# A change to a kernel

A Trainium2 kernel in raw Bass. Each change is traced through the code before it is run; then its result is given, and at the end why.

## The inputs

From the reference program:

~~~python
D_MODEL = 1024
BATCH = 1
SEQ = 512
DEPTH = 2
NORM_EPS = 1e-6
D_FF = 2816
FFN_RES_SCALE = 0.5
A_HEADS = 8
A_HEAD_DIM = 64
A_PATTERNS = ((128, 1), (512, 4), (2048, 16))
A_BLOCK = 128
B_HEADS = 4
B_HEAD_DIM = 128
B_CONV = 4
B_CHUNK = 64
C_D_INNER = 2 * D_MODEL
C_HEAD_DIM = 64
C_HEADS = C_D_INNER // C_HEAD_DIM
C_GROUPS = 4
C_STATE = 128
C_CONV = 4
C_CHUNK = 64
A_WIDTH = A_HEADS * A_HEAD_DIM
B_WIDTH = B_HEADS * B_HEAD_DIM
EVEN_IN = 3 * A_WIDTH + 4 * B_WIDTH + 2 * B_HEADS
C_XBC = C_D_INNER + 2 * C_GROUPS * C_STATE
ODD_IN = C_D_INNER + C_XBC + C_HEADS
N_EVEN = (DEPTH + 1) // 2
N_ODD = DEPTH // 2
HEAD_DIM = 64
FOX_HEADS = 6
DIFF_HEADS = 4
DIFF_QK_DIM = 32
DIFF_V_DIM = 64
DSA_HEADS = 6
DSA_KV_DIM = 64
IDX_HEADS = 4
IDX_DIM = 64
DSA_TOPK = 256
ROPE_THETA = 500000.0
ROPE_FRACTION = 4
Q_BLOCK = 128
FFN_HIDDEN = -(-8 * D_MODEL // (3 * 256)) * 256
MIX_WIDTH = FOX_HEADS * HEAD_DIM + DIFF_HEADS * DIFF_V_DIM + DSA_HEADS * HEAD_DIM
def setup_inputs(seed=0):
    out = dict(first_inputs(seed))
    for name, value in second_inputs(seed + 1).items():
        if name != "x":
            out[name + "_2"] = value
    return out
def setup_inputs(seed=0):
    import zlib
    import numpy as np
    out = dict(_drawn_inputs(seed))
    spreads = {}
    factors = {'odd_conv_b': 3.718,
     'attn_norm_2': 8.0,
     'fox_qn_2': 8.0,
     'fox_kn_2': 8.0,
     'diff_qn_2': 8.0,
     'diff_kn_2': 8.0,
     'diff_lq1_2': 4.202,
     'diff_lk1_2': 4.935,
     'diff_lq2_2': 8.0,
     'diff_lk2_2': 8.0,
     'diff_subln_2': 8.0,
     'dsa_qn_2': 8.0,
     'dsa_kn_2': 8.0,
     'ffn_norm_2': 8.0}
    for name, (base, spread) in spreads.items():
        noise = np.random.default_rng([zlib.crc32(name.encode()), seed]).standard_normal(out[name].shape)
        drawn = base * np.exp(spread * noise) if base else spread * noise
        out[name] = jnp.asarray(drawn.astype(out[name].dtype))
    for name, factor in factors.items():
        out[name] = (out[name] * factor).astype(out[name].dtype)
    return out
~~~

## The kernel

This version passes the check below. Parts that the changes do not touch are left out, as marked.

~~~python
import numpy as np
from contextlib import ExitStack
import concourse.bass as bass
from concourse import mybir
from concourse.alu_op_type import AluOpType as ALU
ACT = mybir.ActivationFunctionType
F32 = mybir.dt.float32
F32R = mybir.dt.float32r
AX = mybir.AxisListType.X
P = 128
S = 512
D = 1024
# ... lines 13 to 30 left out
class Idle:
    def step(self, *args, **kw):
        return self
    matmul = transpose = activation = copy = mul = tensor_tensor = tensor_scalar = tensor_copy = step
    scalar_tensor_tensor = reciprocal = tensor_reduce = tensor_tensor_reduce = step
    max = match_replace = dma_start = then_inc = step
class Engine:
# ... lines 38 to 41 left out
    def wait_ge(self, *step):
        if self.sems is None:
            return
        name, value = self.book[step]
# ... lines 46 to 48 left out
    def up(self, *step, also=(), by=1):
        name = step[0]
        self.count[name] = self.count.get(name, 0) + by
        for s in (step, *also):
# ... lines 53 to 55 left out
    def same(self, *step, of):
        self.book[step] = self.book[of]
    def along(self, g, *name, pace=1):
        self.beside.append([g, name, pace, 0])
    def advance(self, k=1):
        for _ in range(k):
            for line in list(self.beside):
                g, name, pace, _ = line
                line[3] += pace
                while line[3] >= 1:
                    line[3] -= 1
                    if next(g, 0) is None:
                        continue
                    self.beside.remove(line)
                    self.ended.add(name)
                    break
    def finish(self, *name):
        while self.beside and (not name or name not in self.ended):
            self.advance()
class Ring:
    def __init__(self, items):
        self.items, self.n = list(items), 0
    def next(self):
        self.n += 1
        return self.items[(self.n - 1) % len(self.items)]
class Mem:
    def __init__(self, nc, ctx, a, out):
# ... lines 83 to 101 left out
        self.XF = self.listed((self.XH, self.XL))
# ... lines 103 to 154 left out
def by_rows(w, nk, c0, n):
    kg = held_groups(nk, n)[0]
    return [(w[k0 * P:(k0 + kg) * P, c0:c0 + n], kg, n) for k0 in range(0, nk, kg)]
def by_cols(w, nk, c0, n):
    return [(w[k0 * P:(k0 + 4) * P, c:c + 256], 4, 256) for c in range(c0, c0 + n, 256) for k0 in range(0, nk, 4)]
PIECES = ((Q_IQ, 324), (Q_DQ, 512), (Q_DV, 256), (Q_FV, 390), (Q_FQ, 384), (Q_FK, 384), (Q_SQ, 512))
def stage_table(a):
# ... lines 162 to 184 left out
    for l in range(2):
        w, tiles = a["w_in_2"][l], []
        for c0, n in PIECES:
            tiles += by_rows(w, 8, c0, n)
# ... lines 189 to 205 left out
def feed_act(q, M, y=0, steps=1):
    q.advance()
    split_hi(q, M, q.tile + 1 + AHEAD - y)
    q.tile += 1
    q.advance(steps - 1)
def feed_dve(q, M, y=0, steps=1):
    q.advance()
    split_lo(q, M, q.tile + 1 + AHEAD - y)
    q.tile += 1
    q.advance(steps - 1)
def feed_rows(feed, q, M, nk, n, hold=1, fine=False):
    kg, order = held_groups(nk, n, hold)
    for held in order:
        for y in range(len(held)):
            feed(q, M, y, 2 * kg if fine else 1)
def pe_cols(q, M, n, tag, f0, x, nk, ready, ring, freed, after=None, fine=False):
    bs = [M.take(("acc", n, tag, f0 + j), ring.next(), freed(f0 + j)) for j in range(2)]
    for k0 in range(0, nk, 4):
        q.advance()
        t = q.tile
        q.tile += 1
        wh, wl = M.weights(t)
        for j in range(2):
            b, old = bs[j]
            bank, f = M.banks[b][:, :], f0 + j
            if fine and j:
                q.advance()
            for k in range(k0, k0 + 4):
                q.wait_ge("w_lo", t)
                q.wait_ge(*ready(k))
                if k == 0 and old:
                    q.wait_ge(*old)
                js = slice(j * P, (j + 1) * P)
                q.e.matmul(bank, wh[:, k - k0, js], x[0][:, k, :], start=(k == 0), stop=False)
                q.e.matmul(bank, wh[:, k - k0, js], x[1][:, k, :], start=False, stop=False)
                mm = q.e.matmul(bank, wl[:, k - k0, js], x[0][:, k, :], start=False, stop=(k == nk - 1))
                if k == nk - 1:
                    mm.then_inc(*q.up("acc", n, tag, f, also=(("w_used", t),) if j else ()))
                elif k == k0 + 3 and j:
                    mm.then_inc(*q.up("acc", n, tag, f, "used", also=(("w_used", t),)))
            if k == nk - 1 and after:
                after(f)
def pe_rows(q, M, n, tag, x, nk, w, ready, ring, freed, hold=1, fine=False):
    bs = [M.take(("acc", n, tag, m), ring.next(), freed(m)) for m in range(4)]
    kg, order = held_groups(nk, w, hold)
    for held in order:
        ts = []
        for _ in held:
            if not fine:
                q.advance()
            ts.append(q.tile)
            q.tile += 1
        ks = [(k0 + y, y, t) for k0, t in zip(held, ts) for y in range(kg)]
        ends = held[-1] + kg == nk
        turns = [(m, z) for m in range(4) for z in ks] if ends else [(m, z) for z in ks for m in range(4)]
        for i, (m, (k, y, t)) in enumerate(turns):
            b, old = bs[m]
            if fine and i % 2 == 0:
                q.advance()
            bank, ms = M.banks[b][:, 0:w], slice(m * P, (m + 1) * P)
            wh, wl = M.weights(t)
            q.wait_ge("w_lo", t)
            q.wait_ge(*ready(k))
            if k == 0 and old:
                q.wait_ge(*old)
            q.e.matmul(bank, x[0][k][:, ms], wh[:, y, :], start=(k == 0), stop=False)
            q.e.matmul(bank, x[0][k][:, ms], wl[:, y, :], start=False, stop=False)
            mm = q.e.matmul(bank, x[1][k][:, ms], wh[:, y, :], start=False, stop=(k == nk - 1))
            used = (("w_used", t),) if m == 3 and y == kg - 1 else ()
            if k == nk - 1:
                mm.then_inc(*q.up("acc", n, tag, m, also=used))
            elif used:
                mm.then_inc(*q.up("acc", n, tag, m, "used", t, also=used))
def pe_turn(q, M, n, tag, src, ready, order, freed):
    bs = [M.take((tag, n, f), b, freed(f)) for f, b in order]
    for m in range(4):
        for (f, _), (b, old) in zip(order, bs):
            for step in ready(m):
                q.wait_ge(*step)
# ... lines 285 to 379 left out
def turned_pe(q, M, n, h):
# ... lines 381 to 383 left out
    for m in (2 * h, 2 * h + 1):
        for f in range(8):
# ... lines 386 to 389 left out
            c0 = f % 2 * 256 + m % 2 * P
            mm = q.e.transpose(M.banks[b][:, c0:c0 + P], xn_of(M, n)[:, m, f * P:(f + 1) * P], M.IDN)
# ... lines 392 to 441 left out
def out_pe(q, M, n, x, ready):
    nk, row = M.kinds[n]["nk"], M.kinds[n]["row"]
    freed = [lambda m, h=h: ("j_nb", n, m, h) if row is not None else (f"j_h{h}", n, m) for h in range(2)]
    pe_rows(q, M, n, "o0", x, nk, 512, ready, Ring(out_bank(0, m) for m in range(4)), freed[0])
# ... lines 446 to 473 left out
def out_act(q, M, n):
    nk = M.kinds[n]["nk"]
    feed_rows(feed_act, q, M, nk, 512)
    half0_act(q, M, n)
    for _ in range(nk // 2 - HOLD):
        feed_act(q, M)
    join_act(q, M, n)
def out_dve(q, M, n):
    nk = M.kinds[n]["nk"]
    feed_rows(feed_dve, q, M, nk, 512)
    half0_dve(q, M, n)
    for _ in range(nk // 2 - HOLD):
        feed_dve(q, M)
    join_dve(q, M, n)
def first_cols(q, M, n, x, specs, ring, freed, after=None):
# ... lines 489 to 547 left out
def ffn_pe(q, M, n):
    ring = Ring(range(8))
    first_cols(q, M, n, (M.XH, M.XL), [("g", 0), ("u", 0)], ring, lambda tag, f: ("f_silu" if tag == "g" else "f_mul", n, f))
    for j in range(2, NJ, 2):
        pe_cols(q, M, n, "g", j, (M.XH, M.XL), 8, x_ready(n), ring, lambda f: ("f_silu", n, f))
        pe_cols(q, M, n, "u", j, (M.XH, M.XL), 8, x_ready(n), ring, lambda f: ("f_mul", n, f))
    out_pe(q, M, n, M.listed(M.halves(0, NJ)), lambda k: ("f_lo", n, k))
def ffn_act(q, M, n):
    gh = M.halves(0, NJ)[0]
    for j in range(0, NJ, 2):
        for _ in range(4):
            feed_act(q, M)
# ... lines 560 to 568 left out
def ffn_dve(q, M, n):
    gh, gl = M.halves(0, NJ)
    for j in range(0, NJ, 2):
        for _ in range(4):
            feed_dve(q, M)
# ... lines 574 to 581 left out
def softplus_dve(q, x, t1, t2, t3, tag, n, ready):
    e = q.e
    for step in ready:
        q.wait_ge(*step)
# ... lines 586 to 619 left out
def conv_act(q, M, n, j, taps, bias, bufs):
    acc = bufs[j % 4]
    q.wait_ge("acc", n, "c", j)
    if j >= 4:
        q.wait_ge("c_out", n, j - 4)
    q.e.mul(acc, M.ps("acc", n, "c", j)[:, :], M.cp(taps + 4 * j + 3)).then_inc(*q.up("c_mul", n, j))
    q.wait_ge("c_tap", n, j, 0)
    kw = {} if bias is None else dict(bias=M.cp(bias + j))
    q.e.activation(acc, acc, ACT.Silu, **kw).then_inc(*q.up("c_act", n, j))
def conv_dve(q, M, n, j, taps, bufs):
    acc, x = bufs[j % 4], M.ps("acc", n, "c", j)
    for k in (2, 1, 0):
# ... lines 632 to 634 left out
        else:
            q.wait_ge("c_tap", n, j, k + 1)
        q.e.scalar_tensor_tensor(acc[:, s:S], x[:, 0:S - s], M.cp(taps + 4 * j + k), acc[:, s:S], ALU.mult,
                                 ALU.add).then_inc(*q.up("c_tap", n, j, k))
def conv_turn_pe(q, M, n, j, ring, also, bufs):
    freed = ("c_ev_d", n, j) if j % 2 else ("c_ev_a", n, j)
    b, old = M.take(("c_tp", n, j), ring.next(), freed)
    q.wait_ge("c_act", n, j)
    if old:
        q.wait_ge(*old)
    for c in range(4):
        mm = q.e.transpose(M.banks[b][:, c * P:(c + 1) * P], bufs[j % 4][:, c * P:(c + 1) * P], M.IDN)
    mm.then_inc(*q.up("c_tp", n, j, also=also))
def conv_evac_act(q, M, n, j, dst):
    if j % 2 == 0:
        q.wait_ge("c_tp", n, j)
        q.e.copy(dst, M.ps("c_tp", n, j).rearrange("p (c f) -> p c f", f=P)).then_inc(*q.up("c_ev_a", n, j))
def conv_evac_dve(q, M, n, j, dst):
    if j % 2:
        q.wait_ge("c_tp", n, j)
        q.e.tensor_copy(dst, M.ps("c_tp", n, j).rearrange("p (c f) -> p c f", f=P)).then_inc(*q.up("c_ev_d", n, j))
def in_line(q, units):
    begun, at = [], 0
    while at < len(units) or any(y is not None for y in begun[-5:]):
        ready = at < len(units) and all(name in q.ended for name in units[at]["needs"])
# ... lines 660 to 662 left out
def scores_pe(q, M, n, units, xs, rs):
    passes = [[] for _ in range(4)]
    for x in xs:
        u = units[x]
# ... lines 667 to 669 left out
        for step in u["ready"]:
            q.wait_ge(*step)
# ... lines 672 to 675 left out
        if u["add"]:
            left, right, step = u["add"]
            q.wait_ge(*step)
# ... lines 679 to 687 left out
def at_pe(q, M, n, units, bufs, rs, rt, ro):
    sb, tb = bufs
    for x, y3, y5 in in_line(q, units):
        if x is not None:
            u = units[x]
            if u["slot"] == 0:
                u["ob"] = M.take(("at_o", n, u["group"]), ro.next(), ("at_done", n, u["group"]))
            if u["slot"] % u["beside"] == 0:
                scores_pe(q, M, n, units, range(x, x + u["beside"]), rs)
        if y3 is not None:
            y, u = y3, units[y3]
            b, old = M.take(("at_t", n, y), rt.next(), ("at_xd" if y % 2 else "at_xa", n, y))
            q.wait_ge("at_e", n, y)
            if old:
                q.wait_ge(*old)
            for kb in range(u["i"] + 1):
                mm = q.e.transpose(M.banks[b][:, kb * P:(kb + 1) * P], sb[y % len(sb)][:, kb * P:(kb + 1) * P], M.IDN)
            mm.then_inc(*q.up("at_t", n, y))
        if y5 is not None:
            y, u = y5, units[y5]
            if u["slot"] == 0:
                o, old = u["ob"]
                if old:
                    q.wait_ge(*old)
            o = M.bank["at_o", n, u["group"]]
            for step in u["vready"]:
                q.wait_ge(*step)
            q.wait_ge("at_xd" if y % 2 else "at_xa", n, y)
            o0, wide = u["slot"] * 64, u["wide"]
            for kb in range(u["i"] + 1):
                mm = q.e.matmul(M.banks[o][:, o0:o0 + wide],
                                tb[y % len(tb)][:, kb * P:(kb + 1) * P], u["values"](kb, wide),
                                start=(kb == 0), stop=(kb == u["i"]))
            mm.then_inc(*q.up("at_v", n, y))
            if u["then"]:
                u["then"]["pe"](q)
        yield
def at_act(q, M, n, units, bufs):
    sb, tb = bufs
    for x, y3, y5 in in_line(q, units):
        if x is not None:
            u = units[x]
            W, c = (u["i"] + 1) * P, u["group"] % 3 * 8 + u["slot"]
            q.wait_ge("at_m", n, x)
            if u["group"] >= 3:
                q.wait_ge("at_done", n, u["group"] - 3)
            v = sb[x % len(sb)][:, 0:W]
            q.e.activation(v, v, ACT.Exp, bias=M.st_nm[:, c:c + 1], scale=-1.0,
                           accum_out=M.st_l[:, c:c + 1]).then_inc(*q.up("at_e", n, x))
        if y3 is not None and y3 % 2 == 0:
            y, w = y3, (units[y3]["i"] + 1) * P
            q.wait_ge("at_t", n, y)
            if y >= len(tb):
                q.wait_ge("at_v", n, y - len(tb))
            q.e.copy(tb[y % len(tb)][:, 0:w], M.ps("at_t", n, y)[:, 0:w]).then_inc(*q.up("at_xa", n, y))
        if y5 is not None and units[y5]["then"]:
            units[y5]["then"]["act"](q)
        yield
def at_dve(q, M, n, units, bufs):
    sb, tb = bufs
    for x, y3, y5 in in_line(q, units):
        if x is not None:
            u = units[x]
            W, c = (u["i"] + 1) * P, u["group"] % 3 * 8 + u["slot"]
            sv, bv, mask = sb[x % len(sb)][:, 0:W], M.ps("at_s", n, x)[:, 0:W], u["mask"]
            if u["chosen"]:
                q.wait_ge(*u["chosen"])
            if len(mask.shape) == 3:
                sv, bv = (v.rearrange("p (a b) -> p a b", b=P) for v in (sv, bv))
            q.wait_ge("at_s", n, x)
            if x >= len(sb):
                q.wait_ge("at_t", n, x - len(sb))
            if u["group"] >= 3:
                q.wait_ge("at_done", n, u["group"] - 3)
            q.e.tensor_tensor_reduce(sv, bv, mask, -1.0, 3e38, ALU.add, ALU.min,
                                     M.st_nm[:, c:c + 1]).then_inc(*q.up("at_m", n, x))
        if y3 is not None and y3 % 2:
            y, w = y3, (units[y3]["i"] + 1) * P
            q.wait_ge("at_t", n, y)
            if y >= len(tb):
                q.wait_ge("at_v", n, y - len(tb))
            q.e.tensor_copy(tb[y % len(tb)][:, 0:w], M.ps("at_t", n, y)[:, 0:w]).then_inc(*q.up("at_xd", n, y))
        if y5 is not None:
            y, u = y5, units[y5]
            if u["done"]:
                g, c, w = u["group"], u["group"] % 3 * 8, u["slot"] + 1
                bank, r = M.ps("at_o", n, g), M.st_r[:, c:c + w]
                q.wait_ge("at_e", n, y)
                q.e.reciprocal(r, M.st_l[:, c:c + w]).then_inc(*q.up("at_r", n, g))
                q.wait_ge("at_v", n, y)
                q.wait_ge("at_r", n, g)
                u["done"](q, n, g, bank, r)
            if u["then"]:
                u["then"]["dve"](q)
        yield
# ... lines 783 to 787 left out
        yield
def heads(x):
    return x.rearrange("p (h d) -> p h d", d=P)
def hd(x, h):
    return x[:, h * P:(h + 1) * P]
class Rule:
    def __init__(self, blocks):
        (self.KD, self.QDT, self.Dm, self.DT, self.Am, self.AT, self.KT, self.QT, self.Xi, self.XX, self.QK,
         self.junk) = blocks
        self.LT, self.Y, self.WT, self.VN = self.Dm, self.KT, self.QT, self.DT
class Even:
    def __init__(self, M):
        A, R, X = M.AR, M.ARr, M.X
        self.KE = A[:, 18944:18944 + E_N]
        self.QA = [R[:, y:y + 2048].rearrange("p (f s) -> p f s", s=S) for y in (0, 14336)]
        self.KA = [R[:, y:y + 2048].rearrange("p (f s) -> p f s", s=S) for y in (2048, 16384)]
        self.VA, self.ZB = (A[:, y:y + 2048].rearrange("p (m d) -> p m d", m=4) for y in (4096, 6144))
        self.QKV = A[:, 8192:14336].rearrange("p (c f) -> p c f", c=4)
        self.OA = A[:, 0:2048].rearrange("p (f s) -> p f s", s=S)
        self.OB = X[:, 6144:8192].rearrange("p (m d) -> p m d", m=4)
        at = (14336, 14848, 15360, 15872, 0, 512, 1024, 1536), (16384, 16896, 17408, 17920, 2048, 2560, 3072, 3584)
        self.O = [[R[:, y:y + S] for y in ys] for ys in at]
        M.small = M.SM0
        self.GT, self.GB = (M.sm(n).rearrange("p (m d) -> p m d", m=4) for n in (32, 16))
        self.GG, self.sa, self.sb, self.sc, self.ea4 = (M.sm(n) for n in (16, 16, 16, 16, 4))
        self.SQ = M.SC[:, 3584:4608]
        self.QS = M.sm(32)
        self.GC, self.EG, self.EL, self.EK, self.NB, self.OS = (M.sm(16) for _ in range(6))
        self.rules = (Rule([X[:, 512 * i:512 * (i + 1)] for i in range(11)] + [M.scr[3]]),
                      Rule([A[:, 2048 + 512 * i:2560 + 512 * i] for i in range(8)] + M.scr[0:3] + [M.scr[4]]))
        self.ST = M.scr[8]
        self.bufs = (M.scr[0:4], M.scr[4:7])
        self.conv = M.scr[7:9] + [M.WR[:, 0:512], M.WR[:, 512:1024]]
        self.GBf = self.GB.rearrange("p m d -> p (m d)")
    def ke(self, c, n=128):
        return self.KE[:, c:c + n]
    def lvl(self, n):
        return self.ke(E_LV + (n - 1) * P).unsqueeze(1).broadcast_to((P, 4, P))
    def units(self, n):
        out = []
        for i in range(4):
            W = (i + 1) * P
            def done(q, n, g, bank, r, i=i):
                v = self.OA[:, :, i * P:(i + 1) * P].rearrange("p f (h d) -> p f h d", d=64)
                r4 = r.rearrange("p (f h) -> p f h", h=2).unsqueeze(3).broadcast_to((P, 4, 2, 64))
                q.e.tensor_tensor(v, bank[:, :].rearrange("p (f h d) -> p f h d", h=2, d=64), r4,
                                  ALU.mult).then_inc(*q.up("at_done", n, g))
            for h in range(8):
                r0 = 64 * (h % 2)
                out.append(dict(i=i, group=i, slot=h, needs=(), beside=2, wide=128 if h < 7 else 64,
                                then=None, add=None, chosen=None,
                                q=[x[r0:r0 + 64, h // 2, i * P:(i + 1) * P] for x in self.QA],
                                k=lambda W, r0=r0, h=h: [x[r0:r0 + 64, h // 2, 0:W] for x in self.KA],
                                mask=self.ke(E_CM + 512 - W, W),
                                ready=[("qk_lo", n, "k", 3)],
                                vready=[("va_a", n, 2), ("va_d", n, 3)],
                                values=lambda kb, w, h=h: self.VA[:, kb, h * 64:h * 64 + w],
                                done=done if h == 7 else None))
        return out
def bc4(x, c):
# ... lines 848 to 854 stand in the diff
        yield
    yield
    q.wait_ge("nm_d", n, "eps")
    q.e.activation(E.QS, E.QS, ACT.Sqrt).then_inc(*q.up("nm_a", n, "rt"))
    yield
    for c in range(4):
        yield
def norms_dve(q, E, n):
    e, Q3 = q.e, E.QS.rearrange("p (c h) -> p c h", c=4)
    for c in range(4):
        yield
        q.wait_ge("nm_a", n, c)
        e.tensor_reduce(E.QS[:, c * 8:(c + 1) * 8], heads(E.SQ), AX, ALU.add).then_inc(*q.up("nm_d", n, "r", c))
        yield
    q.wait_ge("nm_d", n, "r", 3)
    e.tensor_scalar(E.QS, E.QS, 1.0, EPS, ALU.mult, ALU.add).then_inc(*q.up("nm_d", n, "eps"))
    yield
    yield
    q.wait_ge("nm_a", n, "rt")
    e.reciprocal(E.QS, E.QS).then_inc(*q.up("nm_d", n, "rec"))
    q.wait_ge("nm_d", n, "rec")
    e.tensor_scalar(Q3[:, :, 0:4], Q3[:, :, 0:4], float(P) ** -0.5, None, ALU.mult).then_inc(*q.up("nm_d", n, "qs"))
    q.wait_ge("nm_d", n, "qs")
    for c in range(4):
        v = heads(E.QKV[:, c, 0:1024])
        e.tensor_tensor(v, v, Q3[:, c, :].unsqueeze(2).broadcast_to((P, 8, P)),
                        ALU.mult).then_inc(*q.up("nm_d", n, c))
        yield
def gates_act(q, M, E, n):
    q.wait_ge("gt_d", n, "gt", 3)
    q.e.activation(E.GB, E.GT[:, :, 0:4], ACT.Exp, scale=-1.0).then_inc(*q.up("gt_a", n, "b"))
    q.e.activation(E.ea4, M.rp(R_EA, 4), ACT.Exp).then_inc(*q.up("gt_a", n, "ea"))
    yield
    yield from softplus_act(q, E.sa, "sp_e", n)
    yield
    yield
    yield
    q.wait_ge("gt_d", n, "ek")
    q.e.activation(E.EG, E.GC, ACT.Exp).then_inc(*q.up("gt_a", n, "eg"))
    q.e.activation(E.EL, E.EL, ACT.Exp).then_inc(*q.up("gt_a", n, "el"))
    q.e.activation(E.EK, E.EK, ACT.Exp).then_inc(*q.up("gt_a", n, "ek"))
    yield
def gates_dve(q, M, E, n):
    e, G3 = q.e, E.GG.rearrange("p (m d) -> p m d", m=4)
    yield
    q.wait_ge("gt_a", n, "b")
    e.tensor_scalar(E.GB, E.GB, 1.0, None, ALU.add).then_inc(*q.up("gt_d", n, "b1"))
    q.wait_ge("gt_d", n, "b1")
    e.reciprocal(E.GB, E.GB).then_inc(*q.up("gt_d", n, "b"))
    e.tensor_tensor(G3, E.GT[:, :, 4:8], M.rp(R_EDT, 4).unsqueeze(1).broadcast_to((P, 4, 4)),
                    ALU.add).then_inc(*q.up("gt_d", n, "g"))
    yield from softplus_dve(q, E.GG, E.sa, E.sb, E.sc, "sp_e", n, [("gt_d", n, "g")])
    q.wait_ge("sp_e", n, "sp")
    q.wait_ge("gt_a", n, "ea")
    e.scalar_tensor_tensor(G3, G3, -1.0, E.ea4.unsqueeze(1).broadcast_to((P, 4, 4)), ALU.mult,
                           ALU.mult).then_inc(*q.up("gt_d", n, "gg"))
    yield
    q.wait_ge("gt_p", n)
    e.tensor_copy(E.GC, M.ps("gt_p", n)[:, 0:16]).then_inc(*q.up("gt_d", n, "gc"))
    e.tensor_copy(E.EL, M.ps("gt_p", n)[:, 16:32]).then_inc(*q.up("gt_d", n, "gl"))
    q.wait_ge("gt_d", n, "gc")
    e.tensor_tensor(E.EK, M.ps("gt_p", n)[:, 16:32], E.GC, ALU.subtract).then_inc(*q.up("gt_d", n, "ek"))
# ... lines 917 to 920 left out
    e.scalar_tensor_tensor(E.NB, E.GBf, -1.0, E.EG, ALU.mult, ALU.mult).then_inc(*q.up("gt_d", n, "nb"))
def gates_pe(q, M, E, n, ring):
# ... lines 923 to 925 left out
    b, old = M.take(("gt_p", n), ring.next(), ("gt_d", n, "ek"))
    q.wait_ge("gt_d", n, "gg")
# ... lines 928 to 932 left out
def delta_pe(q, M, E, n, chunks, R, ring):
# ... lines 934 to 947 left out
    for c in chunks:
        qq, k, v = (E.QKV[:, c, 512 * i:512 * (i + 1)] for i in range(3))
        q.wait_ge("gt_d", n, "gg")
        q.wait_ge("nm_d", n, 3)
        q.wait_ge("c_ev_a", n, 10)
        q.wait_ge("c_ev_d", n, 11)
# ... lines 954 to 1062 left out
def delta_dve(q, M, E, n, chunks, R):
# ... lines 1064 to 1067 left out
    for c in chunks:
# ... lines 1069 to 1072 left out
        q.wait_ge("gt_d", n, "nb")
# ... lines 1074 to 1082 left out
        qq = heads(E.QKV[:, c, 0:512])
# ... lines 1084 to 1133 left out
def delta_pool(q, M, E, n, chunks, R):
    e = q.e
    def gated(c):
        q.wait_ge("os_a", n, c)
        q.wait_ge("z_a", n, 0, c)
        q.wait_ge("z_a", n, 1, c)
        e.tensor_tensor(E.OB[:, c, :], E.OB[:, c, :], E.ZB[:, c, :], ALU.mult).then_inc(*q.up("o_n", n, c))
    for c in chunks:
        if c > 1:
            gated(c - 2)
        k, v = (E.QKV[:, c, 512 * i:512 * (i + 1)] for i in (1, 2))
        if c > 1:
            q.wait_ge("d_p", c - 2, "bo")
        else:
            q.wait_ge("acc", n, "z0", 3)
            q.wait_ge("at_v", n, 31)
            q.wait_ge("nm_d", n, 3)
            q.wait_ge("gt_a", n, "ek")
            q.wait_ge("gt_d", n, "nb")
            q.wait_ge("c_ev_a", n, 10)
            q.wait_ge("c_ev_d", n, 11)
# ... lines 1155 to 1163 left out
        e.tensor_tensor(heads(R.Dm), heads(R.Dm), M.kc(K_LOW).unsqueeze(1).broadcast_to((P, 4, P)),
                        ALU.mult).then_inc(*q.up("d_g", c, "dm"))
        q.wait_ge("d_a", c, "et")
        e.tensor_tensor(heads(R.DT), heads(R.DT), M.TRI.unsqueeze(1).broadcast_to((P, 4, P)),
                        ALU.mult).then_inc(*q.up("d_g", c, "dt"))
        yield
        yield
        yield
        q.wait_ge("d_a", c, "at")
        q.wait_ge("d_v", c, "am")
        for s in range(1, 7):
            if s > 1:
                q.wait_ge("d_p", c, ("l1", s - 1))
            e.tensor_tensor(heads(R.LT), heads(R.AT), E.lvl(s), ALU.mult).then_inc(*q.up("d_g", c, "lt", s))
            yield
            yield
        yield
        yield
        yield
        yield
    gated(chunks[-1])
    yield
def turned_heads(q, M, E, n, ring):
    for f in range(4):
        b, old = M.take(("o_tp", n, f), ring.next(), ("o_lo", n, f))
        q.wait_ge("at_done", n, 3)
        if old:
            q.wait_ge(*old)
        for m in range(4):
            mm = q.e.transpose(M.banks[b][:, m * P:(m + 1) * P], E.OA[:, f, m * P:(m + 1) * P], M.IDN)
        mm.then_inc(*q.up("o_tp", n, f))
        yield
def turned_rule(q, M, E, n):
    yield
    yield
    pe_turn(q, M, n, "o_tp", lambda m, f: E.OB[:, m, (f - 4) * P:(f - 3) * P], lambda m: (("os_d", n, "o", m),),
            list(zip(range(4, 8), (2, 3, 6, 7))), lambda f: ("o_lo", n, f))
def rounded(q, M, E, n, f):
    q.wait_ge("o_tp", n, f)
    q.e.mul(E.O[0][f], M.ps("o_tp", n, f)[:, :], 1.0 if f < 4 else M.cp(C_HNORM)).then_inc(*q.up("o_hi", n, f))
def rest(q, M, E, n, f):
    q.wait_ge("o_hi", n, f)
    q.e.scalar_tensor_tensor(E.O[1][f], M.ps("o_tp", n, f)[:, :], 1.0 if f < 4 else M.cp(C_HNORM), E.O[0][f].bitcast(F32),
                             ALU.mult, ALU.subtract).then_inc(*q.up("o_lo", n, f))
def split_heads(split, q, M, E, n):
    for f in range(4):
        split(q, M, E, n, f)
        yield
def split_rule(split, q, M, E, n):
    yield
    yield
    for f in range(4, 8):
        split(q, M, E, n, f)
def late(g, steps=3):
    yield from idle(steps)
    yield from g
def even_pe(q, M, n):
    E, x, xr = M.even, (M.XH, M.XL), x_ready(n)
    ring = Ring(range(8))
    first_cols(q, M, n, x, [("q", 0), ("q", 2)], ring, lambda tag, f: ("qk_lo", n, tag, f))
# ... lines 1224 to 1241 stand in the diff
    q.along(delta_pe(q, M, E, n, (0, 2), E.rules[0], rings[0]))
    q.along(late(delta_pe(q, M, E, n, (1, 3), E.rules[1], rings[1])))
# ... lines 1244 to 1251 stand in the diff
def even_act(q, M, n):
    E = M.even
    q.wait_ge("acc", n - 1, "o1", 3)
    q.e.dma_start(E.KE, M.a["consts_e"]).then_inc(*q.up("econst", n, by=16))
    for tag, dst, scale in (("q", E.QA, 0.125), ("k", E.KA, 1.0)):
        for p in range(2):
            feed_act(q, M)
            feed_act(q, M)
            for f in (2 * p, 2 * p + 1):
                q.wait_ge("acc", n, tag, f)
                q.e.mul(dst[0][:, f, :], M.ps("acc", n, tag, f)[:, :], scale).then_inc(*q.up("qk_hi", n, tag, f))
    feed_rows(feed_act, q, M, 8, 512)
# ... lines 1264 to 1285 stand in the diff
    q.along(late(delta_act(q, M, E, n, (1, 3), E.rules[1])))
    q.finish()
    q.e.activation(M.wm, M.rp(0, 1), ACT.Sqrt)
    q.wait_ge("os_d", n, "eps")
    q.e.activation(E.OS, E.OS, ACT.Sqrt).then_inc(*q.up("os_a", n, "rt"))
    q.along(split_rule(rounded, q, M, E, n))
    out_act(q, M, n)
def even_dve(q, M, n):
    E = M.even
    for tag, dst, scale in (("q", E.QA, 0.125), ("k", E.KA, 1.0)):
        for p in range(2):
            feed_dve(q, M)
            feed_dve(q, M)
            for f in (2 * p, 2 * p + 1):
                q.wait_ge("qk_hi", n, tag, f)
                q.e.scalar_tensor_tensor(dst[1][:, f, :], M.ps("acc", n, tag, f)[:, :], scale,
                                         dst[0][:, f, :].bitcast(F32), ALU.mult,
                                         ALU.subtract).then_inc(*q.up("qk_lo", n, tag, f))
    feed_rows(feed_dve, q, M, 8, 512)
    q.wait_ge("econst", n)
# ... lines 1306 to 1328 stand in the diff
    q.along(split_heads(rest, q, M, E, n))
    q.along(delta_dve(q, M, E, n, (0, 2), E.rules[0]))
    q.along(late(delta_dve(q, M, E, n, (1, 3), E.rules[1])))
    q.finish()
    q.wait_ge("os_d", n, "r", 3)
    q.e.tensor_scalar(E.OS, E.OS, 1.0 / P, EPS, ALU.mult, ALU.add).then_inc(*q.up("os_d", n, "eps"))
    q.wait_ge("os_a", n, "rt")
    q.e.reciprocal(E.OS, E.OS).then_inc(*q.up("os_d", n, "rec"))
    q.wait_ge("os_d", n, "rec")
    for c in range(4):
        v = heads(E.OB[:, c, :])
        q.wait_ge("o_n", n, c)
        q.e.tensor_tensor(v, v, bc4(E.OS, c), ALU.mult).then_inc(*q.up("os_d", n, "o", c))
    q.along(split_rule(rest, q, M, E, n))
    out_dve(q, M, n)
def even_pool(q, M, n):
    E = M.even
    q.along(idle(4))
    q.along(delta_pool(q, M, E, n, (0, 2), E.rules[0]))
    q.along(late(delta_pool(q, M, E, n, (1, 3), E.rules[1])))
    q.finish()
    join_pool(q, M, n)
class Odd:
    def __init__(self, M):
        A, X = M.AR, M.X
        self.Z, self.XS = (A[:, y:y + 8192].rearrange("p (c d) -> p c d", c=4) for y in (0, 8192))
        self.BT, self.CT = (A[:, y:y + 2048].rearrange("p (g s) -> p g s", s=S) for y in (16384, 18432))
        self.BK = M.SC[:, 2560:4608].rearrange("p (c d) -> p c d", c=4)
        M.small = M.SM0
        self.DT, self.AA, self.s1, self.s2, self.s3 = (M.sm(128) for _ in range(5))
        self.e32, self.ED = M.sm(32), M.sm(128)
        self.D3, self.A3 = (x.rearrange("p (c h) -> p c h", c=4) for x in (self.DT, self.AA))
        self.AC, self.EA, self.ET = self.s1, self.s2, self.s3
        piece = lambda k: X[:, k * 512:(k + 1) * 512]
        self.HS = X[:, 0:2048].rearrange("p (g d) -> p g d", g=4)
        self.xd, self.xe = ([piece(k) for k in y] for y in ((4, 6, 8), (5, 7, 9)))
        self.y = [piece(k) for k in (10, 11, 12)]
        self.junk = [piece(13), piece(14)]
        CB = M.sm(384)
        self.cb = [CB[:, k * P:(k + 1) * P] for k in range(3)]
        self.YS = M.sm(16)
def by8(x):
    return x.rearrange("p (h d) -> p h d", d=64)
def of_heads(x, c, g):
    h8 = c * 32 + g * 8
    return x[:, h8:h8 + 8].unsqueeze(2).broadcast_to((P, 8, 64))
def decay_dve(q, M, O, n):
    e = q.e
    yield from softplus_dve(q, O.DT, O.s1, O.s2, O.s3, "sp_o", n, [("dt", n, 3)])
    yield
    q.wait_ge("sp_o", n, "sp")
    q.wait_ge("dc_a", n, "e32")
    e.scalar_tensor_tensor(O.A3, O.D3, -1.0, O.e32.unsqueeze(1).broadcast_to((P, 4, 32)), ALU.mult,
                           ALU.mult).then_inc(*q.up("dc_d", n, "aa"))
    yield
    yield
    q.wait_ge("dc_p", n)
    e.tensor_copy(O.AC, M.ps("dc_p", n)[:, 0:128]).then_inc(*q.up("dc_d", n, "ac"))
    q.wait_ge("dc_d", n, "ac")
    e.tensor_tensor(O.ED, M.ps("dc_p", n)[:, 128:256], O.AC, ALU.subtract).then_inc(*q.up("dc_d", n, "ed"))
def decay_act(q, M, O, n):
# ... lines 1390 to 1411 left out
def ssd_pe(q, M, O, n):
    e, ring = q.e, Ring(range(8))
    q.wait_ge("c_pl", n, 23)
    q.wait_ge("c_ev_a", n, 18)
    q.wait_ge("c_ev_d", n, 19)
# ... lines 1417 to 1546 left out
def ssd_pool(q, M, O, n):
# ... lines 1548 to 1551 left out
    q.wait_ge("c_ev_a", n, 18)
    q.wait_ge("c_ev_d", n, 19)
    for x in range(17):
# ... lines 1555 to 1562 left out
        if x:
# ... lines 1564 to 1575 left out
            q.wait_ge("z_a", n, 3, 3)
            q.wait_ge("s_g", x1, "y")
            e.tensor_tensor(zz, zz, y, ALU.mult).then_inc(*q.up("s_g", x1, "z"))
def odd_pe(q, M, n):
    O, x, xr = M.odd, (M.XH, M.XL), x_ready(n)
    ring, side = Ring(range(6)), Ring((6, 7))
    def turn(j):
        if 2 <= j < 22:
            conv_turn_pe(q, M, n, j - 2, side, (("c_out", n, j - 2),) if j < 18 else (), M.scr)
    first_cols(q, M, n, x, [("c", 0), ("c", 2)], ring, lambda tag, f: ("c_tap", n, f, 0), turn)
    for j in range(4, 24, 2):
        pe_cols(q, M, n, "c", j, x, 8, xr, ring, lambda f: ("c_tap", n, f, 0), turn)
    pe_rows(q, M, n, "z0", M.XF, 8, 512, xr, ring, lambda m: ("z_a", n, 0, m))
    pe_rows(q, M, n, "dt", M.XF, 8, 32, xr, ring, lambda m: ("dt", n, m))
    q.along(decay_pe(q, M, O, n, side))
    for z in range(1, 4):
        pe_rows(q, M, n, f"z{z}", M.XF, 8, 512, xr, ring, lambda m: ("z_a", n, z, m))
    q.finish()
# ... lines 1594 to 1598 left out
def odd_act(q, M, n):
    O = M.odd
    def evac(j):
        if 2 <= j < 22:
            dst = O.XS if j < 18 else O.BK
            o = (j - 2) % 16 * P
            conv_evac_act(q, M, n, j - 2, dst[:, :, o:o + P])
    for p in range(12):
        feed_act(q, M)
        feed_act(q, M)
        for j in (2 * p, 2 * p + 1):
            conv_act(q, M, n, j, C_OCONV, C_OBIAS, M.scr)
            evac(j)
    for z in range(4):
        if z == 1:
            feed_act(q, M)
            q.along(decay_act(q, M, O, n))
        feed_rows(feed_act, q, M, 8, 512)
        for m in range(4):
            q.wait_ge("acc", n, f"z{z}", m)
            q.e.activation(O.Z[:, m, z * 512:(z + 1) * 512], M.ps("acc", n, f"z{z}", m)[:, :],
                           ACT.Silu).then_inc(*q.up("z_a", n, z, m))
    q.finish()
# ... lines 1622 to 1630 left out
def odd_dve(q, M, n):
    O = M.odd
    def evac(j):
        if 2 <= j < 22:
            dst = O.XS if j < 18 else O.BK
            o = (j - 2) % 16 * P
            conv_evac_dve(q, M, n, j - 2, dst[:, :, o:o + P])
    for p in range(12):
        feed_dve(q, M)
        feed_dve(q, M)
        for j in (2 * p, 2 * p + 1):
            conv_dve(q, M, n, j, C_OCONV, M.scr)
            evac(j)
    for z in range(4):
        if z == 1:
            feed_dve(q, M)
# ... lines 1647 to 1651 left out
        feed_rows(feed_dve, q, M, 8, 512)
    q.finish()
# ... lines 1654 to 1669 left out
def odd_pool(q, M, n):
    O = M.odd
    for j in range(16, 24):
# ... lines 1673 to 1676 left out
        q.e.tensor_copy(dst, M.scr[j % 4]).then_inc(*q.up("c_pl", n, j, also=(("c_out", n, j),)))
# ... lines 1678 to 1691 left out
class Mix:
    def __init__(self, M, l):
# ... lines 1694 to 1701 left out
        self.low = {f + k: PJr[:, :, c0 + k * P:c0 + (k + 1) * P] for f, c0, n in (
# ... lines 1703 to 1706 left out
        self.bufs, self.relus, self.squares = (blocks[0:4], blocks[4:7]), blocks[7:9], blocks[9:11]
# ... lines 1708 to 1711 left out
        M.small = M.SM0
# ... lines 1713 to 1744 left out
    def units(self, M, n):
# ... lines 1746 to 1829 left out
def turns_pe(q, M, X, n, blocks, ready, ring):
    for f, col in blocks:
        freed = ("t_lo", n, f) if f < IQ or f > IK else ("t_ix_d" if f % 2 else "t_ix_a", n, f)
        b, old = M.take(("t_p", n, f), ring.next(), freed)
        for step in ready:
            q.wait_ge(*step)
# ... lines 1836 to 1979 left out
    e.activation(X.c3, M.kc(K_CAUS, 512), ACT.Copy, scale=0.0).then_inc(*q.up("c_z", n, 0))
# ... lines 1981 to 2127 left out
def mix_pe(q, M, n):
    X, xr = M.mix[n], x_ready(n)
    ring, side = Ring(range(4)), Ring((7,))
    rs, rt, ro = Ring((4,)), Ring((5,)), Ring((6,))
    for c0, w in PIECES:
        if c0 == Q_IQ:
            first_rows(q, M, n, ("pj", c0), (M.XH, M.XL), w, ring, lambda m: ("pj", n, c0, m))
        else:
            pe_rows(q, M, n, ("pj", c0), M.XF, 8, w, xr, ring, lambda m: ("pj", n, c0, m), fine=True)
        for name in ENDS.get(c0, ()):
            g = index_pe(q, M, X, n, side) if name == "index" else fgates_pe(q, M, X, n, side) if name == "gates" \
                else part_pe(q, M, X, n, name, side)
            q.along(g, name, n)
        if c0 == Q_DV:
            q.along(at_pe(q, M, n, X.units(M, n), X.bufs, rs, rt, ro), "attention", n, pace=0.5)
    rs.items, rt.items, ro.items = [4, 0, 1, 2], [5, 3], [6]
    q.ended.add(("product", n))
    q.finish("attention", n)
    q.finish()
# ... lines 2147 to 2149 left out
def mix_act(q, M, n):
    X = M.mix[n]
    q.along(weights_act(q, M, X, n))
    for c0, w in PIECES:
        feed_rows(feed_act, q, M, 8, w, fine=True)
        for m in range(4):
            q.wait_ge("acc", n, ("pj", c0), m)
            q.e.copy(X.PJ[:, m, c0:c0 + w], M.ps("acc", n, ("pj", c0), m)[:, 0:w]).then_inc(*q.up("pj", n, c0, m))
        for name in ENDS.get(c0, ()):
# ... lines 2159 to 2161 left out
        if c0 == Q_DV:
            q.along(at_act(q, M, n, X.units(M, n), X.bufs), "attention", n, pace=0.5)
    q.ended.add(("product", n))
    q.finish("attention", n)
    q.finish()
# ... lines 2167 to 2172 left out
def mix_dve(q, M, n):
# ... lines 2174 to 2178 left out
    for c0, w in PIECES:
        feed_rows(feed_dve, q, M, 8, w, fine=True)
        for name in ENDS.get(c0, ()):
# ... lines 2182 to 2184 left out
        if c0 == Q_DV:
            q.along(at_dve(q, M, n, X.units(M, n), X.bufs), "attention", n, pace=0.5)
    q.ended.add(("product", n))
    q.finish("attention", n)
    q.finish()
# ... lines 2190 to 2256 left out
        M = Mem(nc, ctx, a, out)
# ... lines 2258 to 2264 left out
        M.freed, M.bank = {}, {}
# ... lines 2266 to 2346 left out
~~~

## The check

Each version is built for the chip and then run in the instruction-level simulator with its race detector on. The run must end, and the outputs must be finite and agree with the reference within bounds. A version can fail by a data race, a semaphore race, a deadlock, NaN or inf, wrong values, a read of memory that it has not written, or a refusal by the build. The simulator fills memory that was never written with NaN and refuses most reads of bytes that still belong to an earlier tile. The race detector takes semaphore waits and drains, with what follows from them, as order. Queue order serves between TensorE's matmuls and transposes, except in the row-tile case below; on another engine it does not order a compute instruction's write after an earlier compute instruction's read, whatever the distance. It also counts as data races, when nothing orders them, two engines on one PSUM bank and 32-partition quadrant, reads included; two matmuls from different row tiles of one tiling mode into one bank and quadrant; and two Pool instructions in which different Q7 cores both read or both write the same 16 partitions, the cores being counted from each operand's start partition. A wait on an engine's compute instruction covers its earlier compute instructions. Most reads of SBUF or PSUM bytes last written under another tensor's name are refused, padding included.

## Change 1, to the kernel above

~~~diff
--- before.py
+++ after.py
@@ -848,7 +848,7 @@
     return x[:, 4 * c:4 * c + 4].unsqueeze(2).broadcast_to((P, 4, P))
 def norms_act(q, E, n):
     for c in range(4):
-        for step in (("c_ev_a", n, 10), ("c_ev_d", n, 11)) if c == 0 else (("nm_d", n, "r", c - 1),):
+        for step in (("c_ev_a", n, 8), ("c_ev_d", n, 9)) if c == 0 else (("nm_d", n, "r", c - 1),):
             q.wait_ge(*step)
         q.e.activation(E.SQ, E.QKV[:, c, 0:1024], ACT.Square).then_inc(*q.up("nm_a", n, c))
         yield
@@ -1224,18 +1224,18 @@
     for j in range(0, 4, 2):
         pe_cols(q, M, n, "k", j, x, 8, xr, ring, lambda f: ("qk_lo", n, "k", f))
     pe_rows(q, M, n, "va", M.XF, 8, 512, xr, ring, lambda m: ("va_d" if m % 2 else "va_a", n, m))
-    pe_rows(q, M, n, "z1", M.XF, 8, 260, xr, ring, lambda m: ("gt_d", n, "gt", m))
+    q.along(at_pe(q, M, n, E.units(n), E.bufs, Ring((4, 5)), Ring((6,)), Ring((7,))), "units")
+    pe_rows(q, M, n, "z1", M.XF, 8, 260, xr, Ring(range(4)), lambda m: ("gt_d", n, "gt", m), fine=True)
     ring, side = Ring((0, 1, 2)), Ring((3,))
     q.along(gates_pe(q, M, E, n, side))
-    q.along(at_pe(q, M, n, E.units(n), E.bufs, Ring((4, 5)), Ring((6,)), Ring((7,))), "units")
     def turn(j):
         if j >= 3:
             conv_turn_pe(q, M, n, j - 3, side, (("c_out", n, j - 3),), E.conv)
     for j in range(0, 12, 2):
         pe_cols(q, M, n, "c", j, x, 8, xr, ring, lambda f: ("c_tap", n, f, 0), turn, fine=True)
-    for j in (12, 13, 14):
-        turn(j)
-    pe_rows(q, M, n, "z0", M.XF, 8, 260, xr, Ring(range(4)), lambda m: ("z_a", n, 0, m), fine=True)
+    q.finish("units")
+    q.along(conv_end((lambda j: None), turn))
+    pe_rows(q, M, n, "z0", M.XF, 8, 260, xr, Ring(range(4, 8)), lambda m: ("z_a", n, 0, m), fine=True)
     q.finish()
     rings = Ring(range(4)), Ring(range(4, 8))
     q.along(turned_heads(q, M, E, n, rings[1]))
@@ -1244,8 +1244,15 @@
     q.finish()
     q.along(turned_rule(q, M, E, n))
     out_pe(q, M, n, E.O, lambda k: ("o_lo", n, k))
-def z_act(q, M, E, n, z, c0, w, fine=False):
-    feed_rows(feed_act, q, M, 8, 260, fine=fine)
+def conv_end(conv, turn):
+    for j in (10, 11):
+        conv(j)
+        yield
+    for j in (12, 13, 14):
+        turn(j)
+        yield
+def z_act(q, M, E, n, z, c0, w):
+    feed_rows(feed_act, q, M, 8, 260, fine=True)
     for m in range(4):
         q.wait_ge("acc", n, f"z{z}", m)
         q.e.activation(E.ZB[:, m, c0:c0 + w], M.ps("acc", n, f"z{z}", m)[:, 0:w], ACT.Silu).then_inc(*q.up("z_a", n, z, m))
@@ -1264,22 +1271,24 @@
     for m in (0, 2):
         q.wait_ge("acc", n, "va", m)
         q.e.copy(E.VA[:, m, :], M.ps("acc", n, "va", m)[:, :]).then_inc(*q.up("va_a", n, m))
+    q.along(at_act(q, M, n, E.units(n), E.bufs), "units")
     z_act(q, M, E, n, 1, 260, 252)
     q.along(gates_act(q, M, E, n))
-    q.along(at_act(q, M, n, E.units(n), E.bufs), "units")
     def evac(j):
         if j >= 3:
             conv_evac_act(q, M, n, j - 3, E.QKV[:, :, (j - 3) * P:(j - 2) * P])
-    for p in range(6):
-        feed_act(q, M, 0, 2)
-        feed_act(q, M, 0, 2)
-        for j in (2 * p, 2 * p + 1):
+    def conv(j):
+        if j >= 0:
             conv_act(q, M, n, j, C_ECONV, None, E.conv)
             evac(j)
-    for j in (12, 13, 14):
-        evac(j)
+    for j in range(12):
+        feed_act(q, M)
+        conv(j - 2)
+        q.advance()
+    q.finish("units")
+    q.along(conv_end(conv, evac))
     q.along(norms_act(q, E, n))
-    z_act(q, M, E, n, 0, 0, 260, fine=True)
+    z_act(q, M, E, n, 0, 0, 260)
     q.finish()
     q.along(split_heads(rounded, q, M, E, n))
     q.along(delta_act(q, M, E, n, (0, 2), E.rules[0]))
@@ -1306,23 +1315,25 @@
     for m in (1, 3):
         q.wait_ge("acc", n, "va", m)
         q.e.tensor_copy(E.VA[:, m, :], M.ps("acc", n, "va", m)[:, :]).then_inc(*q.up("va_d", n, m))
-    feed_rows(feed_dve, q, M, 8, 260)
+    q.along(at_dve(q, M, n, E.units(n), E.bufs), "units")
+    feed_rows(feed_dve, q, M, 8, 260, fine=True)
     for m in range(4):
         q.wait_ge("z_a", n, 1, m)
         q.e.tensor_copy(E.GT[:, m, :], M.ps("acc", n, "z1", m)[:, 252:260]).then_inc(*q.up("gt_d", n, "gt", m))
     q.along(gates_dve(q, M, E, n))
-    q.along(at_dve(q, M, n, E.units(n), E.bufs), "units")
     def evac(j):
         if j >= 3:
             conv_evac_dve(q, M, n, j - 3, E.QKV[:, :, (j - 3) * P:(j - 2) * P])
-    for p in range(6):
-        feed_dve(q, M, 0, 2)
-        feed_dve(q, M, 0, 2)
-        for j in (2 * p, 2 * p + 1):
+    def conv(j):
+        if j >= 0:
             conv_dve(q, M, n, j, C_ECONV, E.conv)
             evac(j)
-    for j in (12, 13, 14):
-        evac(j)
+    for j in range(12):
+        feed_dve(q, M)
+        conv(j - 2)
+        q.advance()
+    q.finish("units")
+    q.along(conv_end(conv, evac))
     q.along(norms_dve(q, E, n))
     feed_rows(feed_dve, q, M, 8, 260, fine=True)
     q.finish()
~~~

### Trace

1. The hunks in order.
 - norms_act: the first wait moves from c_ev_a 10 / c_ev_d 11 to c_ev_a 8 / c_ev_d 9. It guards E.SQ and QKV[:, c, 0:1024].
 - even_pe: at_pe starts before "z1"; z1 goes to banks 0-3 with fine steps. After the conv columns come finish("units"), conv_end beside z0, and z0 on banks 4-7.
 - New conv_end: conv(10), conv(11), then turns 12, 13, 14, one per step. z_act is always fine.
 - even_act: at_act starts before z1. Convs lag two tiles, `conv(j - 2)`; conv_end and then norms_act go along before z0.
 - even_dve: the same shape with at_dve and norms_dve.

2. Bytes behind the new norms wait. `E.QKV[:, c, 0:1024]` is column tiles 0..7 of 128. c_ev_a 8 covers evens 0, 2, 4, 6, 8, and c_ev_d 9 covers odds 1..9. All eight tiles are written by then. As data, the weaker wait is enough.

3. Does E.SQ overlap a live conv buffer? SQ is `M.SC[:, 3584:4608]`; conv buffers are `M.scr[7:9]` and WR[0:1024]. The definition of M.scr is left out. If its blocks are 512-wide slices of SC, SQ is scr[7] and scr[8], used by conv j%4 = 0 and 1, last by j = 8 and 9. The evacuations of 8 and 9 come after PE's transposes of those buffers, and convs 10 and 11 use the two WR blocks. Closed by the choice of 8 and 9.

4. Step counts over z1. In pe_rows with fine, each k gives 4 turns with an advance on every second one, so 8 k's give 16 advances. feed_rows with fine passes `2 * kg` steps per tile, again 16 in total. ACT, DVE and PE agree. DVE waits for econst before this point, so the mask in KE is present. The V evacuations are issued before at_act and at_dve start, and PE waits for them through vready.

5. Step counts over the conv columns. PE: a pair has two tiles (k0 = 0, 4) with two advances each, 24 for six pairs. ACT and DVE: feed advances once and `q.advance()` once, 24 for twelve trips. The totals agree, but where conv(j) falls has moved, so the bank-3 chain needs its own look.

6. Bank 3 is the only item of `side`. turn(j) transposes index j-3 and must wait for the evacuation of index j-4, which `evac` issues inside conv(j-1).
 - turn(4), in PE's tile 5 after advance 11: index 1 needs evacuation 0, in conv(3). ACT runs conv(3) on trip 5, after its advance 11. No later step is needed.
 - turn(5), after PE's advance 12: index 2 needs c_ev_d 1, in DVE's conv(4), which is on trip 6, after `feed_dve` has made advance 13.
 Does advance 13 need PE? The attention has had 16 steps in z1, so this is its step 29. With one unit begun per step x is 28, and at_dve waits for `("at_s", n, x)`. PE issues those scores on even slots in that same step, beyond its wait in turn(5). That would close a cycle: PE waits for c_ev_d 1, DVE for at_s 28. Lines 660 to 662 of in_line are left out, so the unit on this step is likely but not shown. The suspicion stays open as a probable deadlock.

7. The tail on ACT, by hand. The main loop's last trip, j = 11, calls conv(9), whose evac(9) concerns index 6: `conv_evac_act(q, M, n, j - 3, ...)`. So the even evacuations issued on ACT are 0, 2, 4 and 6. finish("units") advances only lines already beside; conv_end is not among them yet.
 Then `q.along(conv_end(conv, evac))` and `q.along(norms_act(q, E, n))` are appended, in that order. The next advance is the first in feed_rows of z_act, and runs each line once, since pace is 1.
 - conv_end, first step: conv(10), that is c_mul 10, c_act 10, then evac(10) for index 7. It is odd, so ACT issues nothing for it. Yield.
 - norms_act, first step: it has no yield before `for step in (("c_ev_a", n, 8), ("c_ev_d", n, 9)) if c == 0`. ACT waits for c_ev_a 8.
 Where is c_ev_a 8 issued? In evac(11), inside conv(11), which is conv_end's second step on the same ACT stream, behind this wait.

8. Can something else satisfy that wait? Only conv_evac_act raises c_ev_a, on even indices, and `up` gives each increment a rising count under the name. For this layer the wait needs the fifth increment and only four are ahead of it. Lines 46 to 48 of wait_ge are left out; the printed part looks up a name and value from the book. The book holds a value even for an instruction later in the stream. The old code waited for c_ev_a 10, but all evacuations had been issued before norms_act was put along, so that wait was behind its producer. The new one is ahead of it.

9. Could another engine free ACT? ACT executes its queue in order, and the evacuation of 8 lies behind the wait. DVE's norms_dve waits for nm_a 0, behind the same ACT wait. DVE's c_ev_d 9 is in its evac(12), and does not raise c_ev_a. The cycle is one instruction stream waiting for its own future instruction, independent of timing.

10. Remaining places. z0 on banks 4-7 follows finish("units"), and M.take passes the old owner's release, so attention scores and outputs are waited for. delta_pe and delta_pool still wait for c_ev_a 10 and c_ev_d 11, while all of conv_end is issued beside z0, before q.finish() ends. Normalizing columns 0:1024 does not touch indices 10 and 11 at columns 1280:1536. No race shows here.

11. Weighing. The ACT self-wait of steps 7 to 9 holds on every schedule. The bank-3 cycle of step 6 would come earlier but rests partly on omitted lines; it has the same kind of outcome. No race or bad read was found ahead of either. The forecast is a deadlock: ACT stops at norms_act's first wait, if PE and DVE have not already stopped at bank 3.

Verdict before the run: it deadlocks (chance of passing: 4 in 100).

### Result

The version deadlocked.

~~~text
DeadlockException: Deadlock detected!
simulate(): machine quiescent with 22 timeline(s) still parked — deadlock:
  core 0 I-20508: parked on SemWait { wait: SyncWait { sync_type: semaphore, id: 173, ant_name: Some("at_m"), wait_mode: sem_ge_imm, wait_value: Some(29), wait_reg: None }, receive_overhead_ns: 8 }
  core 0 I-24779: parked on SemWait { wait: SyncWait { sync_type: semaphore, id: 102, ant_name: Some("at_s"), wait_mode: sem_ge_imm, wait_value: Some(29), wait_reg: None }, receive_overhead_ns: 11 }
  core 0 I-2925: parked on SemWait { wait: SyncWait { sync_type: semaphore, id: 180, ant_name: Some("c_ev_d"), wait_mode: sem_ge_imm, wait_value: Some(1), wait_reg: None }, receive_overhead_ns: 29 }
[cut]
~~~

## Trying a fix

Step 6 found it: at_s 29 is DVE's unit 28, at_m 29 the softmax behind it, c_ev_d 1 the evacuation bank 3 needs. `conv(j - 2)` must precede that advance. Steps 7 to 9 give the second slip: both norms lines must start behind conv_end's evacuations.

~~~diff
--- before.py
+++ after.py
@@ -1283,10 +1283,10 @@
             evac(j)
     for j in range(12):
+        conv(j - 2)
         feed_act(q, M)
-        conv(j - 2)
         q.advance()
     q.finish("units")
     q.along(conv_end(conv, evac))
-    q.along(norms_act(q, E, n))
+    q.along(late(norms_act(q, E, n)))
     z_act(q, M, E, n, 0, 0, 260)
     q.finish()
@@ -1330,10 +1330,10 @@
             evac(j)
     for j in range(12):
+        conv(j - 2)
         feed_dve(q, M)
-        conv(j - 2)
         q.advance()
     q.finish("units")
     q.along(conv_end(conv, evac))
-    q.along(norms_dve(q, E, n))
+    q.along(late(norms_dve(q, E, n)))
     feed_rows(feed_dve, q, M, 8, 260, fine=True)
     q.finish()
~~~

Conv m now follows advance 2m+4, so an odd turn j finds conv j-1 behind advance 2j+2, which PE has made. Norms start on step 4, behind evacuations 8 and 9; delaying DVE too keeps its nm_a wait from blocking c_ev_d 9. Turn 11 still needs conv 10 in conv_end, so the units must have ended within 40 steps, likely at 38. An earlier start of the attention could hide a race, but a pass is likelier. Chance of passing: 77 in 100.

The patched version passed the check.

The run confirms that the patched version ends with agreeing outputs; it was not run on a chip. The patch cures the reported cycle, but no run tested the norms hunks alone. With `idle` left out, "Norms start on step 4" is a guess; if it holds, step 3 would do. "Both norms lines must start behind conv_end's evacuations" also asks too much: on ACT the first norms wait needs only evacuation 8 ahead of it, and on DVE the wait for `nm_a` 0 needs evacuation 9. In "must precede that advance", the must is too strong: turning index 2 after PE's advance 13 would serve too. `turn(11)` still precedes PE's `finish("units")`, so the last attention step that waits for PE must fall within the 40; where it falls rests on the left-out lines of `in_line`.

## Why change 1 failed

The rule comes from the code: a wait must not precede, on its queue, its own producer or work that its producer needs. The Trainium skill's PSUM page calls the VectorE queue strict FIFO and says TensorE's matmuls start and complete in program order. Before the change, `conv_dve` 4 came after advance 12 and before 13, so the same transpose was safe. A chip would hang too.

The trace in hindsight. Step 6 found the reported cycle with the right numbers, but left it "a probable deadlock" because `in_line` is partly omitted. The first run settles that doubt. Step 11 rested the verdict on the other cycle of steps 7 to 9, which that run did not reach. That cycle follows from the code (not run): `norms_act` waits for `c_ev_a` 8 in the step before `conv(11)` issues it. Since the patched version ends, `late(norms_act(q, E, n))` must put that wait behind `conv(11)`. Step 3 rested on the left-out `M.scr`.

To carry over. When stages are delayed against generators that advance beside them, count for each wait the advance at which the waiting engine stops and the advance at which the producer is issued, as here for the reuse of bank 3. The producer must not lie behind that wait on the same queue, and neither it nor anything ahead of it on its own queue may need, directly or through another engine, work that the waiting engine issues behind that wait. A step between the two that needs only earlier work of the waiting engine is safe.
